# A change to a kernel

A Trainium2 kernel in raw Bass. Each change is traced through the code before it is run; then its result is given, and at the end why.

## The inputs

From the reference program:

~~~python
D_MODEL = 1024
BATCH = 1
SEQ = 512
DEPTH = 2
RET_HEADS = 4
RET_QK_DIM = D_MODEL // RET_HEADS
RET_V_DIM = 2 * RET_QK_DIM
RET_QK_W = RET_HEADS * RET_QK_DIM
RET_V_W = RET_HEADS * RET_V_DIM
RET_CHUNK = 128
ROPE_BASE = 10000.0
SB_HEADS = 16
SB_DIM = 64
SB_W = SB_HEADS * SB_DIM
SB_BLOCK = 128
D_FF = 4 * D_MODEL
N_MOD = 6
EPS = 1e-6
GN_EPS = 1e-5
IN_SPLITS = (RET_QK_W, RET_QK_W, RET_V_W, RET_V_W, SB_W, SB_W, SB_W, D_MODEL, D_MODEL)
IN_W = sum(IN_SPLITS)
kernel_name = "hybrid_retention_stickbreaking_gated_block"
_drawn_inputs = setup_inputs
def setup_inputs(seed: int = 0) -> dict:
    key = jax.random.key(seed)
    ks = jax.random.split(key, 16)
    f32 = jnp.float32
    def w(k, shape, fan_in):
        return jax.random.normal(k, shape, f32) * (fan_in ** -0.5)
    def gain(k, shape):
        return 1.0 + 0.02 * jax.random.normal(k, shape, f32)
    return {
        "x": jax.random.normal(ks[0], (BATCH, SEQ, D_MODEL), f32),
        "c": jax.random.normal(ks[1], (BATCH, D_MODEL), f32),
        "norm_mix_g": gain(ks[2], (DEPTH, D_MODEL)),
        "w_in": w(ks[3], (DEPTH, D_MODEL, IN_W), D_MODEL),
        "w_ret_out": w(ks[4], (DEPTH, RET_V_W, D_MODEL), RET_V_W),
        "w_sb_out": w(ks[5], (DEPTH, SB_W, D_MODEL), SB_W),
        "w_mix_out": w(ks[6], (DEPTH, D_MODEL, D_MODEL), D_MODEL),
        "norm_mlp_g": gain(ks[7], (DEPTH, D_MODEL)),
        "w_up": w(ks[8], (DEPTH, D_MODEL, D_FF), D_MODEL),
        "w_down": w(ks[9], (DEPTH, D_FF, D_MODEL), D_FF),
        "w_ada": w(ks[10], (DEPTH, D_MODEL, N_MOD * D_MODEL), D_MODEL),
        "b_ada": 0.02 * jax.random.normal(ks[11], (DEPTH, N_MOD * D_MODEL), f32),
        "final_g": gain(ks[12], (D_MODEL,)),
    }
def setup_inputs(seed=0):
    import zlib
    import numpy as np
    out = dict(_drawn_inputs(seed))
    spreads = {}
    factors = {'norm_mix_g': 3.283, 'norm_mlp_g': 2.876, 'final_g': 2.878}
    for name, (base, spread) in spreads.items():
        noise = np.random.default_rng([zlib.crc32(name.encode()), seed]).standard_normal(out[name].shape)
        drawn = base * np.exp(spread * noise) if base else spread * noise
        out[name] = __import__('jax').numpy.asarray(drawn.astype(out[name].dtype))
    for name, factor in factors.items():
        out[name] = (out[name] * factor).astype(out[name].dtype)
    return out
~~~

## The kernel

This version passes the check below. Parts that the changes do not touch are left out, as marked.

~~~python
import math
from contextlib import ExitStack
import numpy as np
import concourse.bass as bass
from concourse import mybir
P = 128
D = 1024
SEQ = 512
DEPTH = 2
KT = D // P
TB = SEQ // P
UNIT = 256
IN_W = 11264
RET_HEADS, RET_QK, RET_V = 4, 256, 512
SB_HEADS, SB_DIM = 16, 64
# ... lines 16 to 52 left out
HALF = SEQ // 2
HALVES = (slice(0, HALF), slice(HALF, SEQ))
# ... lines 55 to 64 left out
PAIRS = KT // 2
T1, T2, T3, T4 = range(4)
# ... lines 67 to 71 left out
    layer, at = divmod(2 * pair + unit, LAYER_UNITS)
# ... lines 73 to 82 left out
        self.eng, self.sem, self.base, self.count = eng, sem, 0, 0
# ... lines 84 to 91 left out
def hybrid_trunk(nc, x, c, norm_mix_g, w_in, w_ret_out, w_sb_out, w_mix_out, norm_mlp_g,
# ... lines 93 to 98 left out
    with ctx:
        def sb(name, shape, dt=f32):
            return ctx.enter_context(nc.sbuf_tensor(name, shape, dt))
        def sem(name):
            return ctx.enter_context(nc.semaphore(name))
# ... lines 104 to 107 left out
        y_hi = sb("y_hi", [P, KT, SEQ], f32r)
        y_lo = sb("y_lo", [P, KT, SEQ], f32r)
        first_y = nc.alloc_sbuf_tensor_at("first_y", [P, 2, KT, SEQ], f32, offset=y_base)
        ya_base = nc.sbuf_base
        ya = sb("ya", [P, KT, SEQ])
# ... lines 113 to 126 left out
        t_hi = nc.alloc_sbuf_tensor_at("t_hi", [P, 4, PAIRS, HALF], f32r, offset=slab_base)
        t_lo = nc.alloc_sbuf_tensor_at("t_lo", [P, 4, PAIRS, HALF], f32r, offset=work_base + 4 * 2048)
        wx_hi = nc.alloc_sbuf_tensor_at("wx_hi", [P, 2, 3, PAIRS, P], f32r, offset=work_base + 4 * 6144)
        wx_lo = nc.alloc_sbuf_tensor_at("wx_lo", [P, 2, 3, PAIRS, P], f32r, offset=ya_base)
# ... lines 131 to 133 left out
        before = sb("before", [P, P + 1])
# ... lines 135 to 162 left out
        x_tok = ya[:, :, :].rearrange("p a b -> p (a b)").rearrange("p (t d) -> p t d", t=TB)
        qk = part(0, 4, SEQ)
        qk_hi = y_hi[:, 4:8, :]
        v_lo = y_lo[:, 4:8, :]
        g_ret = part(4096, TB, SEQ)
        p_ret = part(P_AT, CAUSAL)
        p_hi = y_hi[:, 4:8, :].rearrange("p a b -> p (a b)")[:, 0:CAUSAL]
# ... lines 170 to 178 left out
        ada_rows = sb("ada_rows", [P, UNIT])
        v_next, v_sb = (part(at, TB, UNIT) for at in (0, 5120))
        terms = part(6144, 2, CAUSAL)
        causal_t, carry_t = slab[:, 0:CAUSAL], slab[:, CAUSAL:2 * CAUSAL]
        logits = slab[:, 2 * CAUSAL:4 * CAUSAL].rearrange("p (a n) -> p a n", a=2)
        gate_t = part(8704, SEQ)
        sg = part(0, KT, SEQ)
        merged_t = part(4096, 2, SEQ)
        relu_t = part(0, 2, SEQ)
        u_t = part(1024, 2, SEQ)
# ... lines 189 to 196 stand in the diff
        proj = ctx.enter_context(nc.psum_tensor("proj", [P, 2, SEQ], f32))
        att = ctx.enter_context(nc.psum_tensor("att", [P, 6, SEQ], f32))
        att_flat = att[:, :, :].rearrange("p b n -> p (b n)")
        at_layer = (part(6144, 2, SEQ), part(7168, SEQ))
        at_mlp = (part(0, 2, SEQ), part(1024, SEQ))
        TAIL_BANKS = (4, 5)
        def chain_bank(q):
            return att[:, q % 2, 0:HALF]
# ... lines 205 to 211 stand in the diff
            return att[:, 2 + g % 2, 0:HALF]
        def tail_late(j):
            return att[:, TAIL_BANKS[j], 0:HALF]
        def turned_out(t, half):
            return att[:, (2, 0)[t - 1] + half, :] if t in (1, 2) else proj[:, half, :]
        def final_ms(t):
# ... lines 218 to 224 left out
        def v_of(t):
            return att[:, 4 + t, :] if t < 2 else proj[:, t - 2, :]
# ... lines 227 to 266 left out
            sem("gate_used"), sem("merged_sum"), sem("merged_half"), sem("merged_ready"))
        u_ready, u_half, u_split = sem("u_ready"), sem("u_half"), sem("u_split")
        y_turned, y_stored, y_stored_dve = (
            sem("y_turned"), sem("y_stored"), sem("y_stored_dve"))
        dve_own, act_own = sem("dve_own"), sem("act_own")
        h_summed, t_made, t_half, t_ready = sem("h_summed"), sem("t_made"), sem("t_half"), sem("t_ready")
# ... lines 273 to 280 stand in the diff
        win_v, wret_v, wsb_v, wmix_v, wup_v, wdown_v, wada_v = map(
            tiles, (w_in, w_ret_out, w_sb_out, w_mix_out, w_up, w_down, w_ada))
        block = ctx.enter_context(nc.Block())
        @block.sync
        def _(sp):
            bias_rows = b_ada.rearrange("l (n p) -> (l n) p", p=P)
# ... lines 287 to 349 left out
        @block.gpsimd
        def _(pool):
# ... lines 352 to 369 left out
            pool.memset(ya[:, :, :], 0.0).then_inc(ya_cleared, 1)
            counted = 0
            def seven_low(layer, unit):
# ... lines 373 to 375 left out
                for k in range(0, KT, 2):
                    ins = pool.tensor_tensor(w_lo[:, 2 * s, k:k + 2, :], w_raw[:, s, k:k + 2, 0:P],
                                             w_hi[:, 2 * s, k:k + 2, :], ALU.subtract)
                ins.then_inc(seven_lo, 1)
                pool.wait_ge(seven_hi, 5 * q + 2)
                for k in range(0, KT, 4):
                    ins = pool.tensor_tensor(w_lo[:, 2 * s + 1, k:k + 4:2, :], sums_31[:, 0, k // 2:k // 2 + 2, :],
                                             w_hi[:, 2 * s + 1, k:k + 4:2, :], ALU.subtract)
                ins.then_inc(seven_lo, 1)
                pool.wait_ge(seven_hi, 5 * q + 3)
                for i in range(0, PAIRS, 2):
                    ins = pool.tensor_tensor(wx_lo[:, s, 0, i:i + 2, :], sums_31[:, 1, i:i + 2, :],
                                             wx_hi[:, s, 0, i:i + 2, :], ALU.subtract)
                ins.then_inc(seven_lo, 1)
                pool.wait_ge(seven_hi, 5 * q + 5)
                for k in range(1, KT, 4):
                    ins = pool.tensor_tensor(w_lo[:, 2 * s + 1, k:k + 3:2, :], w_raw[:, s, k:k + 3:2, P:2 * P],
                                             w_hi[:, 2 * s + 1, k:k + 3:2, :], ALU.subtract)
                ins.then_inc(lo_ready, 4)
            for layer in range(DEPTH):
                for unit, j, ks in low_order(layer):
# ... lines 397 to 403 left out
                    for k in range(ks.start, ks.stop, 2):
                        ins = pool.tensor_tensor(w_lo[:, slot, k:k + 2, :], w_raw[:, s, k:k + 2, P * j:P * (j + 1)],
                                                 w_hi[:, slot, k:k + 2, :], ALU.subtract)
                    ins.then_inc(lo_ready, (ks.stop - ks.start) // KH)
        @block.scalar
        def _(act):
# ... lines 410 to 424 left out
            for k in range(KT):
                if k % 2:
                    act.wait_ge(x_turned, k + 1)
                    act.activation(x_T[:, k, :], att[:, k % 6, :], ACT.Copy).then_inc(x_ready, 1)
# ... lines 429 to 432 left out
            def split_weights(pair, unit, j, part_of=None):
# ... lines 434 to 437 left out
                ins = act.activation(w_hi[:, 2 * s + j, ks, :], w_raw[:, s, ks, P * j:P * (j + 1)], ACT.Copy)
                if part_of != 0:
                    ins.then_inc(hi_ready, 2)
            def split_half(pair, unit, j, kh):
# ... lines 442 to 444 left out
                act.activation(w_hi[:, 2 * s + j, ks, :], w_raw[:, s, ks, P * j:P * (j + 1)],
                               ACT.Copy).then_inc(hi_ready, 1)
            def seven_split(pair, unit, which):
# ... lines 448 to 450 left out
                if which == 0:
                    act.wait_ge(raw_in[s], 16 * (pair + unit // 2 + 1))
                    ins = act.activation(w_hi[:, slot, :, :], w_raw[:, s, :, 0:P], ACT.Copy)
                elif which == 1:
                    act.wait_ge(sums_made, 3 * q + 1)
                    ins = act.activation(w_hi[:, slot + 1, 0:KT:2, :], sums_31[:, 0, :, :], ACT.Copy)
                elif which == 2:
# ... lines 458 to 464 stand in the diff
            def products(pair, unit, j):
                act.wait_ge(proj_done, 2 * plain(pair, unit) + j + 1)
            def added(pair, unit, half):
                act.wait_ge(bank_free[half], plain(pair, unit) + 2)
            def root(n, t):
                rstd = rstd_of(t)
                act.wait_ge(ms_done, 2 * n + t + 1)
                own.link(act.activation(rstd, rstd, ACT.Ln, bias=eps_c[:, :]))
                act.activation(rstd, rstd, ACT.Exp, scale=-0.5).then_inc(rstd_ready, 1)
            def copy_rows(i):
                act.wait_ge(rows_done, i + 1)
                cols = P * FIRST_PIECES[i][2]
                act.activation(row_sum[:, i % 2, 0:cols], att[:, 4 + i % 2, 0:cols], ACT.Copy).then_inc(rows_copied, 1)
            def final_root(t):
                act.wait_ge(ms_done, 4 * DEPTH + t + 1)
                own.link(act.activation(final_ms(t), final_ms(t), ACT.Ln, bias=eps_c[:, :]))
                act.activation(ret_rstd[:, 2 * t:2 * t + 2].rearrange("p (a b) -> p a b", b=1), final_ms(t),
                               ACT.Exp, scale=-0.5).then_inc(rstd_ready, 1)
                act.wait_ge(rstd_ready, 4 * DEPTH + t + 1)
            def store_second(t, turned):
                act.wait_ge(y_turned, turned)
                act.activation(x_tok[:, t, SEQ:2 * SEQ], turned_out(t, 1), ACT.Copy,
                               scale=final_rstd(t)).then_inc(y_stored, 1)
# ... lines 488 to 500 left out
            def first_root():
                act.wait_ge(ms_done, 2)
                own.link(act.activation(att[:, 0, :], att[:, 0, :], ACT.Ln, bias=eps_c[:, :]))
                act.activation(att[:, 0, :], att[:, 0, :], ACT.Exp, scale=-0.5).then_inc(rstd_ready, 2)
            def first_high(k):
# ... lines 506 to 510 left out
                else:
                    act.activation(h_hi[:, k, :], x_rooted[:, k - 4, :], ACT.Identity,
                                   bias=n_shift[:, k:k + 1], scale=n_scale[:, k:k + 1]).then_inc(h_half, 2)
# ... lines 514 to 560 left out
            def copy_ada(layer, i, batch):
                act.wait_ge(ada_added, 6 * layer + 3 * i + batch + 1)
                act.activation(ada_rows[:, :], att[:, ADA_BANK, 0:UNIT], ACT.Copy).then_inc(ada_copied, 1)
# ... lines 564 to 567 left out
            for layer in range(DEPTH):
# ... lines 569 to 588 left out
                for i in range(RET_LOOPS):
                    pair = first + RET_PAIRS * i
                    for j in range(2):
# ... lines 592 to 608 left out
                        for n in range(2):
                            act.wait_ge(qk_rotated, 2 * head + n + 1)
                            act.activation(qk_hi[:, 2 * n:2 * n + 2, :], qk[:, 2 * n:2 * n + 2, :],
                                           ACT.Copy).then_inc(qk_half, 1)
# ... lines 613 to 618 left out
                        for t in (2, 3, 0, 1):
                            act.activation(v_hi[:, t, :], v_of(t), ACT.Copy).then_inc(v_half, 1)
                        for half in range(2):
                            split_weights(pair, u + 5, half)
                        for n, j in enumerate((0, 1, 3, 2)):
                            act.wait_ge(probs_made, 4 * head + n + 1)
                            act.activation(p_hi[:, OFF[j]:OFF[j] + WID[j]], p_ret[:, OFF[j]:OFF[j] + WID[j]],
                                           ACT.Copy).then_inc(probs_half, 1)
                        for n in range(4):
                            if n == 2:
                                act.preload_act_table_set(EXP_LN)
                                act.wait_ge(moments_ready, head + 1)
                                own.link(act.activation(ret_rstd[:, :], moments[:, :, 1], ACT.Ln, bias=gn_eps_c[:, :],
                                                        scale=1.0 / RET_V))
                                act.activation(ret_rstd[:, :], ret_rstd[:, :], ACT.Exp,
                                               scale=-0.5).then_inc(ret_rstd_ready, 1)
                            unit, half = u + 4 + n // 2, n % 2
                            products(pair, unit, half)
                            act.activation(g_ret[:, n, :], proj[:, half, :], ACT.Sigmoid).then_inc(sig_ready, 1)
# ... lines 638 to 645 left out
                def store_k(pair, unit, half):
                    products(pair, unit, half)
                    act.activation(k_hi[:, half, :], proj[:, half, :], ACT.Copy).then_inc(k_half, 1)
                def store_q(pair, unit, half):
                    products(pair, unit, half)
                    act.activation(q_hi[:, half, :], proj[:, half, :], ACT.Copy,
                                   scale=SB_DIM ** -0.5).then_inc(q_half, 1)
                    split_weights(pair, unit + 2, half)
                def store_v(pair, unit, half, to=v_next):
                    products(pair, unit, half)
                    act.activation(to[:, 2 * half:2 * half + 2, :],
                                   proj[:, half, :].rearrange("p (a n) -> p a n", a=2),
                                   ACT.Copy).then_inc(bank_free[half], 1)
                def gate(pair, unit, half, dst, done):
                    products(pair, unit, half)
                    sigmoid(dst, proj[:, half, :]).then_inc(done, 1)
                    split_weights(pair, unit + 2, half)
                def logs(n):
                    for a in range(2):
                        act.wait_ge(z_done, 2 * n + a + 1)
                        own.link(act.activation(terms[:, a, :], scores_of(a), ACT.Abs))
                        own.link(act.activation(terms[:, a, :], terms[:, a, :], ACT.Exp, scale=-1.0))
# ... lines 668 to 671 left out
                def head_pair_out(n, tile):
                    act.wait_ge(sb_done, n + 1)
                    act.activation(y_hi[:, tile, :], att[:, SB_OUT_BANK:SB_OUT_BANK + 1, :], ACT.Copy).then_inc(sb_half, 1)
# ... lines 675 to 686 left out
                def group(pair, g, at, last):
                    n = 8 * layer + 2 * g
                    logs(n)
                    for half in range(2):
                        act.wait_ge(gate_used, 8 * layer + 2 * g + half + 1)
                        products(pair, at, half)
                        act.activation(gate_t, proj[:, half, :], ACT.Sigmoid).then_inc(bank_free[half], 1)
# ... lines 694 to 712 left out
                    if last:
                        products(pair, at + 2, 0)
                        act.activation(sg[:, 2, :], proj[:, 0, :], ACT.Sigmoid).then_inc(bank_free[0], 1)
                        split_weights(pair, at + 4, 0)
                        products(pair, at + 2, 1)
                        act.activation(sg[:, 3, :], proj[:, 1, :], ACT.Sigmoid).then_inc(bank_free[1], 1)
# ... lines 719 to 739 left out
                for m in range(4):
                    for half in range(2):
                        act.wait_ge(merged_sum, KT * layer + 2 * m + half + 1)
                        act.activation(h_hi[:, 2 * m + half, :], merged_t[:, half, :], ACT.Copy).then_inc(merged_half, 1)
# ... lines 744 to 747 left out
                        split_weights(first, MIX + m + 2, half)
                        added(first, MIX + m, half)
                        square(2 * layer + 1, 2 * m + half, at_mlp)
                norm_tail(2 * layer + 1, first, MIX + 2, at_mlp)
                def split_t(which):
                    act.wait_ge(t_made, 4 * layer + which + 1)
                    act.activation(t_hi[:, which, :, :], t_sum[:, which, :, :], ACT.Copy).then_inc(t_half, 1)
# ... lines 755 to 764 stand in the diff
                        if m < 3:
                            seven_split(pair, at + 1, which)
                        elif which in (0, 4):
                            split_weights(pair, at + 1, which // 4)
                    if m == 0:
                        products(pair - 4, MLP + 7, 1)
# ... lines 771 to 797 stand in the diff
                    for m in range(4):
                        if f >= FIRST_SEVEN:
                            up_seven(pair, f, m)
                            continue
                        for half in range(2):
                            k = 2 * m + half
                            products(pair, MLP + m, half)
                            act.activation(relu_t[:, half, :], proj[:, half, :], ACT.Relu).then_inc(bank_free[half], 1)
                            act.wait_ge(u_ready, KT * (4 * layer + f) + k + 1)
                            act.activation(y_hi[:, k, :], u_t[:, half, :], ACT.Copy).then_inc(u_half, 1)
                            split_weights(pair, MLP + m + 2, half)
                def down(pair, f, last):
                    for m in range(4 if not last else 2 if layer < DEPTH - 1 else 3):
                        for half in range(2):
# ... lines 812 to 816 left out
                            elif not last:
                                for which in ((0,), (1, 2, 3, 4))[half]:
                                    seven_split(pair + 4, MLP, which)
                                if f == FIRST_SEVEN - 1:
                                    for which in ((T1, T2), (T3, T4))[half]:
# ... lines 822 to 840 left out
        @block.tensor
        def _(pe):
# ... lines 843 to 882 left out
            def first_products(ks, js=(0, 1)):
                for j in js:
# ... lines 885 to 887 left out
                    for k in ks:
                        if j == js[0]:
                            pe.wait_ge(h_ready, 2 * (k + 1))
                        for m, (w, a) in enumerate(((w_hi, h_hi), (w_hi, h_lo), (w_lo, h_hi))):
                            last = pe.matmul(proj[:, j, :], w[:, j, k, :], a[:, k, :],
# ... lines 893 to 929 left out
            def turn_ada(layer, i, batch):
                pe.wait_ge(ada_copied, 6 * layer + 3 * i + batch + 1)
                for j in range(2):
                    last = pe.transpose(att[:, ADA_BANK, UNIT + P * j:UNIT + P * (j + 1)],
                                        ada_rows[:, P * j:P * (j + 1)], ident[:, :])
# ... lines 935 to 940 left out
            def half_unit(pair, unit, j, hi, lo, tile_ready=None, between=None, between_at=KT // 2):
# ... lines 942 to 945 left out
                for k in range(KT):
# ... lines 947 to 950 left out
                    for n, (w, a) in enumerate(((w_hi, hi), (w_hi, lo), (w_lo, hi))):
                        last = pe.matmul(proj[:, j, :], w[:, slot, k, :], a[:, k, :],
# ... lines 953 to 1076 left out
            def normed_unit(n, pair, unit, buffers):
                for t in range(2):
                    k0 = 0
                    for step in (1, 1, 1, 1, 1, 1, 1, 1) if t == 0 else (1, 1, 1, 1, 4):
                        for j in range(2):
# ... lines 1082 to 1085 left out
                            for k in range(k0, k0 + step):
                                if j == 0:
                                    pe.wait_ge(h_ready, NORM_STEPS * n + KT * t + k + 1)
                                for m, (w, a) in enumerate(((w_hi, h_hi), (w_hi, h_lo), (w_lo, h_hi))):
                                    last = pe.matmul(proj[:, j, HALVES[t]], w[:, slot, k, :], a[:, k, HALVES[t]],
# ... lines 1091 to 1096 left out
            for layer in range(DEPTH):
                first = layer * LAYER_PAIRS
                for i in range(RET_LOOPS):
# ... lines 1100 to 1151 left out
                    first_unit(pair, 12, y_hi, y_lo, gated_ready, (4, 4))
                    for m in range(1, 4):
                        whole_unit(pair, 12 + m, y_hi, y_lo)
# ... lines 1155 to 1215 left out
                for m in range(6):
                    hi, lo, unit = (y_hi, y_lo, SB_OUT + m) if m < 4 else (h_hi, h_lo, SB_OUT + m)
# ... lines 1218 to 1222 left out
                def half_product(n, w, at, rows, bank, begins, ends):
                    for i in range(PAIRS):
                        for j, (b, a) in enumerate(((0, 0), (0, 1), (1, 0))):
                            last = pe.matmul(bank, w[b][at(i)], rows[a](i), start=begins and i == j == 0,
                                             stop=ends and i == PAIRS - 1 and j == 2, skip_group_check=True)
                    last.then_inc(made[n], 1)
                wx, wide, t = (wx_hi, wx_lo), (w_hi, w_lo), (t_hi, t_lo)
                def h_block(odd, tokens):
                    return [lambda i, h=h: h[:, 2 * i + odd, HALVES[tokens]] for h in (h_hi, h_lo)]
                def t_block(which):
                    return [lambda i, x=x: x[:, which, i, :] for x in t]
                def in_slot(slot, odd):
                    return lambda i: (slice(None), slot, 2 * i + odd, slice(None))
                def in_extra(s, n):
                    return lambda i: (slice(None), s, n, i, slice(None))
                def fourth(pair, f, m):
                    q, s = seven(layer, f, m), m % 2
                    pe.wait_ge(lo_ready, 8 * pair + 4 * (MLP + m) + 4 + LO_CREDIT)
                    pe.wait_ge(joined_22, q + 1)
                    half_product(4, wide, in_slot(2 * s + 1, 1), t_block(T4), chain_bank(q), False, True)
# ... lines 1243 to 1256 stand in the diff
                    pe.wait_ge(sums_lo, q + 1)
                    pe.wait_ge(first_copied, q + 1)
# ... lines 1259 to 1266 stand in the diff
                def quarter(pair, f):
                    for m in range(4):
                        if m == f == 0:
                            normed_unit(2 * layer + 1, pair, MLP, at_mlp)
                        elif f < FIRST_SEVEN:
                            whole_unit(pair, MLP + m, h_hi, h_lo)
                        else:
                            up_seven(pair, f, m)
                    for m in range(4 if f < QUARTERS - 1 else 2 if layer < DEPTH - 1 else 3):
                        for half in range(2):
                            begins = m == half == 0
                            half_unit(pair, MLP + 4 + m, half, y_hi, y_lo,
                                      (lambda k: pe.wait_ge(u_split, KT * (4 * layer + f) + k + 1)) if begins else None,
# ... lines 1280 to 1283 left out
                if layer < DEPTH - 1:
                    tail_units(2 * layer + 2, first + 4 * (QUARTERS - 1), MLP + 6, y_hi, y_lo, at_layer)
                else:
                    final_unit(first + 4 * (QUARTERS - 1), MLP + 7, y_hi, y_lo, at_layer)
# ... lines 1288 to 1299 left out
        @block.vector
        def _(dve):
# ... lines 1302 to 1316 left out
            dve.tensor_tensor(c_act[:, :], c_act[:, :], vecs[:, 0, :], ALU.mult).then_inc(c_ready, 1)
            def add_square(n, k, buffers):
                if 1 <= k <= KT - 2:
# ... lines 1320 to 1323 left out
                    dve.tensor_tensor(sq_sum, sq[:, 0, :] if k == 1 else sq_sum, sq[:, k % 2, :],
                                      ALU.add).then_inc(sq_used, 2 if k in (1, 6) else 1)
            def add_last_square(n, t, buffers):
# ... lines 1327 to 1329 left out
                dve.tensor_tensor(sq_sum, sq_sum, buffers[0][:, 0, HALVES[t]], ALU.add).then_inc(sq_used, 1)
# ... lines 1331 to 1333 left out
            def weigh_rows(acc, raw, done):
                own.link(dve.tensor_scalar(acc, raw[:, 0, :], c_act[:, 0:1], None, ALU.mult))
                for k in range(1, KT):
                    ins = dve.scalar_tensor_tensor(acc, raw[:, k, :], c_act[:, k:k + 1], acc, ALU.mult, ALU.add)
# ... lines 1338 to 1348 left out
            def take_first(i):
# ... lines 1350 to 1352 left out
                if which == 0:
                    ins = dve.tensor_tensor(n_shift[:, cols], att[:, 1, cols], mod[:, cols], ALU.add)
                else:
                    scale = slice(KT + tile, KT + tile + n)
                    own.link(dve.scalar_tensor_tensor(mod[:, scale], att[:, 1, scale], 1.0, mod[:, scale], ALU.add, ALU.add))
                    ins = dve.tensor_tensor(n_scale[:, cols], mod[:, scale], vecs[:, 1, cols], ALU.mult)
                ins.then_inc(first_taken, 1)
                dve.wait_ge(first_taken, i + 1)
            def first_scale(k):
# ... lines 1362 to 1365 left out
                dve.scalar_tensor_tensor(att[:, 2 + k % 2, :], x_T[:, k, :], n_scale[:, k:k + 1], att[:, 0, :],
                                         ALU.mult, ALU.mult).then_inc(x_normed, 2)
            def first_low(k):
                dve.wait_ge(h_half, 2 * (k + 1))
                dve.scalar_tensor_tensor(h_lo[:, k, :], att[:, 2 + k % 2, :], n_shift[:, k:k + 1], h_hi[:, k, :],
                                         ALU.add, ALU.subtract).then_inc(h_ready, 2)
            def first_rooted(k):
                dve.tensor_tensor(x_rooted[:, k - 4, :], x_T[:, k, :], att[:, 0, :], ALU.mult).then_inc(x_normed, 2)
            def first_whole(k):
                if k >= 6:
                    dve.wait_ge(h_ready, 2 * (k - 1))
                own.mark(dve.tensor_scalar(att[:, 2 + k % 2, :], x_rooted[:, k - 4, :], n_scale[:, k:k + 1],
                                           n_shift[:, k:k + 1], ALU.mult, ALU.add))
            def first_rest(k):
                own.settle()
                dve.wait_ge(h_half, 2 * (k + 1))
                dve.tensor_tensor(h_lo[:, k, :], att[:, 2 + k % 2, :], h_hi[:, k, :], ALU.subtract).then_inc(h_ready, 2)
# ... lines 1383 to 1401 left out
            def scale_and_shift(layer, which):
# ... lines 1403 to 1405 left out
                own.mark(dve.scalar_tensor_tensor(n_scale[:, ds(KT * n, KT)], mod[:, ds(shift + KT, KT)], 1.0,
                                                  gain[:, ds(layer * KT, KT)], ALU.add, ALU.mult))
# ... lines 1408 to 1411 left out
            def take_ada(layer, i, batch):
# ... lines 1413 to 1417 left out
                ins = dve.tensor_tensor(cols, cols, turned, ALU.add)
# ... lines 1419 to 1430 left out
            def add_tail(n, j, t, pair, unit, gate_col):
# ... lines 1432 to 1435 left out
                else:
                    products(pair, unit, j)
                    dve.scalar_tensor_tensor(x, tail_late(j), gate, x, ALU.mult, ALU.add).then_inc(tail_added, 1)
            def scale_step(n, g):
# ... lines 1440 to 1444 left out
                dve.scalar_tensor_tensor(scaled(g), x_T[:, k, HALVES[t]], n_scale[:, ds(KT * n + k, 1)],
                                         rstd_of(t), ALU.mult, ALU.mult).then_inc(x_normed, 1)
            def low_step(n, g):
                k, t = g % KT, g // KT
                dve.wait_ge(h_half, NORM_STEPS * n + g + 1)
                dve.scalar_tensor_tensor(h_lo[:, k, HALVES[t]], scaled(g), n_shift[:, ds(KT * n + k, 1)],
                                         h_hi[:, k, HALVES[t]], ALU.add, ALU.subtract).then_inc(h_ready, 1)
            def add_part_square(n, k, t, buffers):
# ... lines 1453 to 1455 left out
                dve.tensor_tensor(sq_sum, sq_sum, buffers[0][:, k % 2, HALVES[t]], ALU.add).then_inc(sq_used, 1)
# ... lines 1457 to 1501 left out
            def apply_gain(k, cols):
                dve.tensor_scalar(y_T[:, k, cols], x_T[:, k, cols], vecs[:, 5, k:k + 1], None,
                                  ALU.mult).then_inc(x_normed, 1)
            def store_first(t, turned):
                dve.wait_ge(y_turned, turned)
                dve.tensor_scalar(x_tok[:, t, 0:SEQ], turned_out(t, 0), final_rstd(t), None,
                                  ALU.mult).then_inc(y_stored_dve, 1)
# ... lines 1509 to 1530 left out
            for layer in range(DEPTH):
                first = layer * LAYER_PAIRS
                dve.sem_inc(ada_summed, ADA_CREDIT)
                for i in range(RET_LOOPS):
                    pair = first + RET_PAIRS * i
                    for h in range(2):
# ... lines 1537 to 1543 left out
                        for n in range(2):
# ... lines 1545 to 1555 left out
                            dve.tensor_tensor(b, b, rot_too, ALU.add).then_inc(qk_rotated, 1)
# ... lines 1557 to 1559 left out
                        for n in range(2):
                            dve.wait_ge(qk_half, 2 * head + n + 1)
                            dve.tensor_tensor(qk_lo[:, 2 * n:2 * n + 2, :], qk[:, 2 * n:2 * n + 2, :],
                                              qk_hi[:, 2 * n:2 * n + 2, :], ALU.subtract).then_inc(qk_ready, 1)
# ... lines 1564 to 1570 left out
                        for j in (0, 1, 3, 2):
                            dve.tensor_tensor(p_ret[:, OFF[j]:OFF[j] + WID[j]], att_flat[:, OFF[j]:OFF[j] + WID[j]],
                                              decay_t[:, 0:WID[j]], ALU.mult).then_inc(probs_made, 1)
# ... lines 1574 to 1594 left out
                        own.mark(dve.tensor_tensor(mean_diff[:, :], stats[:, :, 1], stats[:, :, 4], ALU.subtract))
                        own.mark(dve.tensor_tensor(moments[:, :, 0], stats[:, :, 1], stats[:, :, 4], ALU.add))
                        own.link(dve.tensor_tensor(moments[:, :, 1], stats[:, :, 2], stats[:, :, 5], ALU.add))
                        own.link(dve.scalar_tensor_tensor(mean_diff[:, :], mean_diff[:, :], RET_V / 4.0,
                                                          mean_diff[:, :], ALU.mult, ALU.mult))
                        own.link(dve.tensor_scalar(moments[:, :, 0], moments[:, :, 0], 0.5, None, ALU.mult))
                        dve.tensor_tensor(moments[:, :, 1], moments[:, :, 1], mean_diff[:, :],
                                          ALU.add).then_inc(moments_ready, 1)
                        dve.wait_ge(ret_rstd_ready, head + 1)
                        for t in range(TB):
                            dve.tensor_scalar(qk[:, t, :], att[:, RET_BANKS[t], :], moments[:, t, 0:1],
                                              ret_rstd[:, t:t + 1], ALU.subtract, ALU.mult).then_inc(ret_normed, 1)
# ... lines 1607 to 1610 left out
                        for e in range(4):
# ... lines 1612 to 1615 left out
                            own.link(dve.tensor_tensor(gated_t, g_ret[:, e, :], att[:, TURNED_BANKS[e], :], ALU.mult))
                            own.link(dve.tensor_copy(y_hi[:, 4 * h + e, :], gated_t))
                            dve.tensor_tensor(y_lo[:, 4 * h + e, :], gated_t, y_hi[:, 4 * h + e, :],
                                              ALU.subtract).then_inc(ret_gated, 1)
                            dve.wait_ge(ret_gated, 4 * head + e + 1)
                    for m in range(4):
                        for half in range(2):
                            products(pair, 12 + m, half)
                            k = 2 * m + half
                            free(dve.tensor_tensor(ya[:, k, :], ya[:, k, :], proj[:, half, :], ALU.add), half)
# ... lines 1626 to 1636 left out
                def log_weights(n, a):
                    dve.wait_ge(log_ready, 2 * n + a + 1)
                    own.link(dve.scalar_tensor_tensor(terms[:, a, :], scores_of(a), 0.0, terms[:, a, :],
                                                      ALU.max, ALU.add))
                    own.link(dve.tensor_tensor_scan(logits[:, a, ::-1], carry_t[:, ::-1], terms[:, a, ::-1],
                                                    0.0, ALU.mult, ALU.add))
                    dve.tensor_tensor(logits[:, a, :], scores_of(a), logits[:, a, :],
                                      ALU.subtract).then_inc(logits_ready, 1)
# ... lines 1645 to 1647 left out
                def low_output(n, tile):
                    dve.wait_ge(sb_half, n + 1)
                    dve.tensor_tensor(y_lo[:, tile, :], att[:, SB_OUT_BANK:SB_OUT_BANK + 1, :], y_hi[:, tile, :],
                                      ALU.subtract).then_inc(sb_ready, 1)
                def low_k(n):
                    dve.wait_ge(k_half, n + 1)
                    free(dve.tensor_tensor(k_lo[:, n % 2, :], proj[:, n % 2, :], k_hi[:, n % 2, :],
                                           ALU.subtract), n % 2)
                def low_q(n):
                    dve.wait_ge(q_half, n + 1)
                    free(dve.scalar_tensor_tensor(q_lo[:, n % 2, :], proj[:, n % 2, :], SB_DIM ** -0.5,
                                                  q_hi[:, n % 2, :], ALU.mult, ALU.subtract), n % 2)
# ... lines 1660 to 1672 left out
                def group(pair, g, at, last):
                    n = 8 * layer + 2 * g
                    for half in range(2):
                        log_weights(n, half)
                        taken(pair, at, half)
                        dve.tensor_tensor(ya[:, ds(2 * g + half, 1), :], ya[:, ds(2 * g + half, 1), :],
                                          gate_t.rearrange("p (a n) -> p a n", a=1), ALU.mult).then_inc(gate_used, 1)
# ... lines 1680 to 1701 left out
                for m in range(6):
                    for half in range(2):
                        k = 2 * (m % 4) + half
                        if m < 4:
                            products(first, SB_OUT + m, half)
                            free(dve.tensor_tensor(merged_t[:, half, :], proj[:, half, :], sg[:, k, :], ALU.mult), half)
                            taken(first, SB_OUT + m, half)
                            dve.tensor_tensor(merged_t[:, half, :], merged_t[:, half, :], ya[:, k, :],
                                              ALU.add).then_inc(merged_sum, 1)
                            dve.wait_ge(merged_half, KT * layer + k + 1)
                            dve.tensor_tensor(h_lo[:, k, :], merged_t[:, half, :], h_hi[:, k, :],
                                              ALU.subtract).then_inc(merged_ready, 1)
# ... lines 1714 to 1717 left out
                def sum_h(i):
                    dve.tensor_tensor(ya[:, 2 * i:2 * i + 2, :], h_hi[:, 2 * i:2 * i + 2, :], h_lo[:, 2 * i:2 * i + 2, :],
                                      ALU.add).then_inc(h_summed, 1)
                def sum_t(which):
                    b11, b12, b21, b22 = (ya[:, odd:KT:2, HALVES[tokens]] for odd in range(2) for tokens in range(2))
                    t = [t_sum[:, n, :, :] for n in range(4)]
                    if which == T1:
                        dve.wait_ge(h_summed, PAIRS * (layer + 1))
                        ins = dve.tensor_tensor(t[T1], b11, b12, ALU.subtract)
                    elif which == T2:
                        dve.wait_ge(t_made, 4 * layer + 1)
                        ins = dve.tensor_tensor(t[T2], b22, t[T1], ALU.add)
                    elif which == T3:
                        ins = dve.tensor_tensor(t[T3], b22, b12, ALU.subtract)
                    else:
                        dve.wait_ge(t_made, 4 * layer + 2)
                        ins = dve.tensor_tensor(t[T4], t[T2], b21, ALU.subtract)
                    ins.then_inc(t_made, 1)
                def low_t(which):
                    dve.wait_ge(t_half, 4 * layer + which + 1)
                    dve.tensor_tensor(t_lo[:, which, :, :], t_sum[:, which, :, :], t_hi[:, which, :, :],
                                      ALU.subtract).then_inc(t_ready, 1)
                def sum_weights(pair, f, m):
                    q, s, block = seven(layer, f, m), m % 2, raw_block(m % 2)
                    dve.wait_ge(raw_in[s], 16 * (pair + (MLP + m) // 2 + 1))
                    if q > 0:
                        dve.wait_ge(seven_lo, 3 * q)
# ... lines 1745 to 1798 stand in the diff
                        low_u(f, 2 * m + 1)
                def quarter(pair, f, last):
                    for m in range(4):
                        if f >= FIRST_SEVEN:
                            up_seven(pair, f, m)
                            continue
                        for half in range(2):
# ... lines 1806 to 1808 left out
                            dve.tensor_tensor(u_t[:, half, :], relu_t[:, half, :], relu_t[:, half, :],
                                              ALU.mult).then_inc(u_ready, 1)
                            dve.wait_ge(u_half, n + 1)
                            dve.tensor_tensor(y_lo[:, k, :], u_t[:, half, :], y_hi[:, k, :],
                                              ALU.subtract).then_inc(u_split, 1)
                    for m in range(4 if not last else 2 if layer < DEPTH - 1 else 3):
                        for half in range(2):
# ... lines 1816 to 1819 left out
                            if f == FIRST_SEVEN - 1:
                                for i in ((0, 1), (2, 3))[half] if m == 0 else ():
                                    sum_h(i)
                                for which in ((T1, T2), (T3, T4))[half] if m == 1 else ():
# ... lines 1824 to 1828 left out
                            if f == FIRST_SEVEN - 1 and k in (5, 6):
                                for which in ((T1, T2), (T3, T4))[k - 5]:
                                    low_t(which)
                            if last and layer < DEPTH - 1:
                                dve.memset(ya[:, 2 * k, :], 0.0)
                                dve.memset(ya[:, 2 * k + 1, :], 0.0)
# ... lines 1835 to 1869 left out
~~~

## The check

Each version is built for the chip and then run in the instruction-level simulator with its race detector on. The run must end, and the outputs must be finite and agree with the reference within bounds. A version can fail by a data race, a semaphore race, a deadlock, NaN or inf, wrong values, a read of memory that it has not written, or a refusal by the build. The simulator fills memory that was never written with NaN and refuses most reads of bytes that still belong to an earlier tile.

## Change 1, to the kernel above

~~~diff
--- before.py
+++ after.py
@@ -189,8 +189,7 @@
         y_T = part(2048, KT, SEQ)
         t_sum = part(2048, 4, PAIRS, HALF)
         sums_31 = slab[:, 4 * PAIRS * HALF:4 * PAIRS * HALF + 2 * PAIRS * P].rearrange("p (a i n) -> p a i n", a=2, i=PAIRS)
-        sums_24 = ya[:, 6:8, :].rearrange("p a n -> p (a n)").rearrange("p (a i n) -> p a i n", a=2, i=PAIRS)
-        fifth = ada_rows
+        fifth = relu_t[:, 1, 0:HALF]
         def raw_block(s):
             return w_raw[:, s, :, :].rearrange("p k n -> p (k n)").rearrange("p (i q n) -> p q i n", i=PAIRS, q=4)
         A11, A21, A12, A22 = range(4)
@@ -205,7 +204,11 @@
         def second_bank(q):
             return att[:, 2 + q % 2, 0:HALF]
         def fifth_bank(q):
-            return att[:, 4 + q % 2, 0:HALF]
+            return att[:, 2 + q % 2, HALF:SEQ]
+        def u_bank(k):
+            return att[:, 4 + k % 2, :]
+        def sums_24(m):
+            return (att[:, 4:6, :] if m == 0 else proj[:, :, :]).rearrange("p a (i n) -> p a i n", i=PAIRS)
         def rstd_of(t):
             return att[:, t, 0:HALF]
         def scaled(g):
@@ -273,8 +276,8 @@
         sums_made, seven_hi, seven_lo, sums_lo = (
             sem("sums_made"), sem("seven_hi"), sem("seven_lo"), sem("sums_lo"))
         made = [None] + [sem(f"made{n}") for n in range(1, 8)]
-        first_copied, sixth_copied, fifth_copied, chain_copied = (
-            sem("first_copied"), sem("sixth_copied"), sem("fifth_copied"), sem("chain_copied"))
+        first_copied, sixth_copied, fifth_copied = sem("first_copied"), sem("sixth_copied"), sem("fifth_copied")
+        u_relued = sem("u_relued")
         joined_11, joined_12, joined_22 = sem("joined_11"), sem("joined_12"), sem("joined_22")
         def tiles(w):
             return w.rearrange("l (k p) n -> p l k n", p=P)
@@ -458,7 +461,7 @@
                     ins = act.activation(wx_hi[:, s, 0, :, :], sums_31[:, 1, :, :], ACT.Copy)
                 elif which == 3:
                     act.wait_ge(sums_made, 3 * q + 3)
-                    ins = act.activation(wx_hi[:, s, 1:3, :, :], sums_24, ACT.Copy)
+                    ins = act.activation(wx_hi[:, s, 1:3, :, :], sums_24(m), ACT.Copy)
                 else:
                     ins = act.activation(w_hi[:, slot + 1, 1:KT:2, :], w_raw[:, s, 1:KT:2, P:2 * P], ACT.Copy)
                 ins.then_inc(seven_hi, 1)
@@ -755,10 +758,11 @@
                 def high_u(f, k):
                     n = KT * (4 * layer + f) + k
                     act.wait_ge(u_ready, n + 1)
-                    act.activation(y_hi[:, k, :], u_t[:, k % 2, :], ACT.Copy).then_inc(u_half, 1)
-                def take_chain(q):
+                    act.activation(y_hi[:, k, :], u_bank(k), ACT.Copy).then_inc(u_half, 1)
+                def relu_second(q):
                     act.wait_ge(made[4], q + 1)
-                    act.activation(relu_t[:, 1, 0:HALF], chain_bank(q), ACT.Copy).then_inc(chain_copied, 1)
+                    act.wait_ge(joined_22, q + 1)
+                    act.activation(u_t[:, 1, :], att[:, q % 2, :], ACT.Relu, scale=-1.0).then_inc(u_relued, 1)
                 def up_seven(pair, f, m):
                     q, at = seven(layer, f, m), MLP + m
                     def ahead(which):
@@ -771,27 +775,36 @@
                     else:
                         act.wait_ge(made[7], q)
                     ahead(0)
+                    if m > 0:
+                        high_u(f, 2 * m - 2)
                     act.wait_ge(made[1], q + 1)
+                    if m > 0:
+                        act.wait_ge(joined_11, q)
                     act.activation(relu_t[:, 0, 0:HALF], chain_bank(q), ACT.Copy).then_inc(first_copied, 1)
                     ahead(1)
                     act.wait_ge(made[5], q + 1)
                     if m > 0:
                         act.wait_ge(joined_22, q)
-                    act.activation(fifth[:, :], fifth_bank(q), ACT.Copy).then_inc(fifth_copied, 1)
+                    act.activation(fifth, fifth_bank(q), ACT.Copy).then_inc(fifth_copied, 1)
                     ahead(2)
+                    if m > 0:
+                        relu_second(q - 1)
                     ahead(3)
-                    if m > 0:
-                        take_chain(q - 1)
                     ahead(4)
                     act.wait_ge(made[6], q + 1)
+                    if m > 0:
+                        act.wait_ge(joined_12, q)
                     act.activation(relu_t[:, 0, HALF:SEQ], chain_bank(q), ACT.Copy).then_inc(sixth_copied, 1)
                     if m > 0:
                         high_u(f, 2 * m - 1)
-                    high_u(f, 2 * m)
+                    act.wait_ge(joined_12, q + 1)
+                    act.wait_ge(joined_11, q + 1)
+                    act.activation(u_t[:, 0, :], att[:, 2 + q % 2, :], ACT.Relu).then_inc(u_relued, 1)
                     if m == 3:
+                        high_u(f, 2 * m)
                         act.wait_ge(made[7], q + 1)
                         split_weights(pair, at + 2, 0)
-                        take_chain(q)
+                        relu_second(q)
                         high_u(f, 2 * m + 1)
                         split_weights(pair, at + 2, 1)
                 def up(pair, f):
@@ -1243,14 +1256,12 @@
                 def up_seven(pair, f, m):
                     q, s = seven(layer, f, m), m % 2
                     pe.wait_ge(seven_lo, 3 * q + 1)
-                    if q >= 2:
-                        pe.wait_ge(chain_copied, q - 1)
+                    if m >= 2:
+                        pe.wait_ge(u_ready, KT * (4 * layer + f) + 2 * m - 2)
                     half_product(1, wide, in_slot(2 * s, 0), h_block(0, 0), chain_bank(q), True, False)
                     if f == FIRST_SEVEN and m == 0:
                         pe.wait_ge(t_ready, 4 * layer + 4)
                     pe.wait_ge(seven_lo, 3 * q + 3)
-                    if q >= 2:
-                        pe.wait_ge(joined_12, q - 1)
                     half_product(5, wx, in_extra(s, 0), t_block(T1), fifth_bank(q), True, False)
                     if m > 0:
                         fourth(pair, f, m - 1)
@@ -1259,8 +1270,6 @@
                     half_product(6, wx, in_extra(s, 1), t_block(T2), chain_bank(q), False, False)
                     pe.wait_ge(fifth_copied, q + 1)
                     half_product(3, wx, in_extra(s, 2), h_block(1, 1), fifth_bank(q), False, True)
-                    if q >= 2:
-                        pe.wait_ge(joined_11, q - 1)
                     half_product(2, wide, in_slot(2 * s, 1), h_block(1, 0), second_bank(q), True, True)
                     pe.wait_ge(sixth_copied, q + 1)
                     half_product(7, wide, in_slot(2 * s + 1, 0), t_block(T3), chain_bank(q), False, False)
@@ -1745,54 +1754,54 @@
                     dve.tensor_tensor(sums_31, block[:, A21:A21 + 1, :, :].to_broadcast([P, 2, PAIRS, P]),
                                       block[:, A11:A22 + 1:3, :, :], ALU.add).then_inc(sums_made, 1)
                     dve.wait_ge(sums_made, 3 * q + 1)
-                    dve.scalar_tensor_tensor(sums_24[:, 0, :, :], block[:, A11, :, :], -1.0, sums_31[:, 1, :, :],
+                    dve.scalar_tensor_tensor(sums_24(m)[:, 0, :, :], block[:, A11, :, :], -1.0, sums_31[:, 1, :, :],
                                              ALU.mult, ALU.subtract).then_inc(sums_made, 1)
                     dve.wait_ge(sums_made, 3 * q + 2)
-                    dve.tensor_tensor(sums_24[:, 1, :, :], block[:, A12, :, :], sums_24[:, 0, :, :],
+                    dve.tensor_tensor(sums_24(m)[:, 1, :, :], block[:, A12, :, :], sums_24(m)[:, 0, :, :],
                                       ALU.subtract).then_inc(sums_made, 1)
                 def low_sums(f, m):
                     q, s = seven(layer, f, m), m % 2
                     dve.wait_ge(seven_hi, 5 * q + 4)
-                    dve.tensor_tensor(wx_lo[:, s, 1:3, :, :], sums_24, wx_hi[:, s, 1:3, :, :],
+                    dve.tensor_tensor(wx_lo[:, s, 1:3, :, :], sums_24(m), wx_hi[:, s, 1:3, :, :],
                                       ALU.subtract).then_inc(sums_lo, 1)
                 def low_u(f, k):
                     dve.wait_ge(u_half, KT * (4 * layer + f) + k + 1)
-                    dve.tensor_tensor(y_lo[:, k, :], u_t[:, k % 2, :], y_hi[:, k, :], ALU.subtract).then_inc(u_split, 1)
-                def square_u(j, bound):
-                    dve.scalar_tensor_tensor(u_t[:, j, :], relu_t[:, j, :], 0.0, relu_t[:, j, :], bound,
+                    dve.tensor_tensor(y_lo[:, k, :], u_bank(k), y_hi[:, k, :], ALU.subtract).then_inc(u_split, 1)
+                def square_first(q):
+                    dve.wait_ge(u_relued, 2 * q + 1)
+                    dve.tensor_tensor(u_bank(0), u_t[:, 0, :], att[:, 2 + q % 2, :], ALU.mult).then_inc(u_ready, 1)
+                def square_second(q):
+                    dve.wait_ge(u_relued, 2 * q + 2)
+                    dve.scalar_tensor_tensor(u_bank(1), u_t[:, 1, :], -1.0, att[:, q % 2, :], ALU.mult,
                                              ALU.mult).then_inc(u_ready, 1)
                 def join_22(q):
                     dve.wait_ge(made[7], q + 1)
                     dve.wait_ge(fifth_copied, q + 1)
-                    dve.tensor_tensor(relu_t[:, 1, HALF:SEQ], fifth[:, :], chain_bank(q), ALU.add).then_inc(joined_22, 1)
-                def square_second(q):
-                    dve.wait_ge(chain_copied, q + 1)
-                    dve.wait_ge(joined_22, q + 1)
-                    square_u(1, ALU.min)
+                    dve.tensor_tensor(att[:, q % 2, HALF:SEQ], fifth, chain_bank(q), ALU.add).then_inc(joined_22, 1)
                 def up_seven(pair, f, m):
                     q = seven(layer, f, m)
                     if m > 0:
+                        square_first(q - 1)
                         join_22(q - 1)
-                        low_u(f, 2 * m - 2)
                     if m < 3:
                         sum_weights(pair, f, m + 1)
+                    if m > 0:
+                        low_u(f, 2 * m - 2)
+                        square_second(q - 1)
+                    if m < 3:
                         low_sums(f, m + 1)
-                    if m > 0:
-                        square_second(q - 1)
                     dve.wait_ge(made[3], q + 1)
                     dve.wait_ge(sixth_copied, q + 1)
-                    dve.tensor_tensor(relu_t[:, 0, HALF:SEQ], relu_t[:, 0, HALF:SEQ], fifth_bank(q),
+                    dve.tensor_tensor(fifth_bank(q), relu_t[:, 0, HALF:SEQ], fifth_bank(q),
                                       ALU.add).then_inc(joined_12, 1)
                     if m > 0:
                         low_u(f, 2 * m - 1)
                     dve.wait_ge(made[2], q + 1)
                     dve.wait_ge(first_copied, q + 1)
-                    dve.tensor_tensor(relu_t[:, 0, 0:HALF], relu_t[:, 0, 0:HALF], second_bank(q),
+                    dve.tensor_tensor(second_bank(q), relu_t[:, 0, 0:HALF], second_bank(q),
                                       ALU.add).then_inc(joined_11, 1)
-                    dve.wait_ge(joined_12, q + 1)
-                    dve.wait_ge(joined_11, q + 1)
-                    square_u(0, ALU.max)
                     if m == 3:
+                        square_first(q)
                         join_22(q)
                         low_u(f, 2 * m)
                         square_second(q)
~~~

### Trace

1. The diff, hunk by hunk.
- `sums_24` moves from `ya[:, 6:8]` to PSUM: `att[:, 4:6, :]` for m == 0, otherwise `proj`. `fifth` moves from `ada_rows` to `relu_t[:, 1, 0:HALF]`.
- `fifth_bank(q)` moves from bank 4+q%2 to bank 2+q%2, columns HALF:SEQ. `u_bank(k)` is new, in att bank 4+k%2.
- `chain_copied` goes and `u_relued` comes.
- ScalarE: `sums_24(m)`, `high_u` from `u_bank`, `relu_second`, relu of `att[:, 2+q%2, :]`, extra waits on `joined_11` and `joined_12`.
- TensorE: the waits on `chain_copied`, `joined_12` and `joined_11` go; a `u_ready` wait comes for m >= 2.
- VectorE: joins write in PSUM, squares write `u_bank`, and the order is changed.

2. Operand rules. Does a VectorE instruction take two PSUM tensors? `sums_24(m)[:, 0]` is made from two SBUF inputs, and `[:, 1]` reads one PSUM input. `low_sums`, `low_u`, both squares and all three joins each read one PSUM and one SBUF tensor. All PSUM writes are f32. GpSimd's subtracts read `sums_31`, `w_raw`, `w_hi` and `wx_hi` only and write `w_lo` and `wx_lo`, so they never meet PSUM. Shapes: `p a (i n)` with i=4 gives n=128, matching [P,2,4,128]. The binding of `m` inside `seven_split` is in left-out lines.

3. Values. The first square is relu(x)*x. The second is (relu(-x) * -1) * x = relu(-x)^2, which agrees with the old `min` form. Nothing changes numerically here.

4. Space reuse in SBUF. `relu_t` is words 0..1023 of the work area, `u_t` 1024..2047, `t_sum` starts at 2048. Is `fifth` overwritten before `join_22(q-1)` reads it? For m > 0 ScalarE waits `joined_22 >= q` first; at m=0 the preceding quarter's `relu_second` already waited for it. `relu_t[:, 0, 0:HALF]` is guarded by `joined_11 >= q`, its other half by `joined_12 >= q`. `u_t[:, 0]` is rewritten after `joined_12 >= q+1`, which VectorE issues after `square_first(q-1)`. These close.

5. `sums_24` in PSUM. Trip m=0: VectorE writes proj for m+1=1, after its own adds of the preceding down part. m=1 writes proj for 2 after `low_sums` for 1, which waited `seven_hi >= 5*q+4`, that is, ScalarE's read. m=2 likewise for 3. The down part's PE writes to proj follow `sums_lo >= q+1` in `up_seven` m=3. For m=0 of the next quarter the sums sit in banks 4,5 after the last `low_u`, and `square_first` at m=1 overwrites bank 4 after `low_sums`. Whether `ADA_BANK` is busy in those banks during the down part is in left-out lines.

6. Bank reuse by TensorE. Product 1 at m=2 writes bank q%2, last read by `square_second(q-2)`. The wait is `KT * (...) + 2`, met only after both squares of q-2. At m=3 it is +4, the squares of m=1. At m=0 and 1 the old users are from the last quarter, closed by the `u_split` waits of the down part. The same wait covers product 5 into bank 2+q%2.

7. Deadlock, middle trip m=1 (q=1). VectorE: `square_first(0)` needs `u_relued >= 1`, issued by ScalarE at the end of m=0; then `join_22(0)` needs `made[7] >= 1`. ScalarE: `high_u(0)` needs that square, then first copy, fifth copy, `relu_second(0)` needs `made[4] >= 1`. TensorE: `fourth` follows product 5 and needs `joined_22 >= 1`. VectorE: `low_u(0)`, `square_second(0)` needs `u_relued >= 2`, then `low_sums` needs the `ahead(3)` that follows. Then sixth copy, join_12, `low_u(1)`, join_11, relu. Last trip m=3: relu, `square_first`, `high_u(6)`, `join_22`, `fourth`, `relu_second`, `low_u(6)`, `square_second`. No cycle. `u_relued` comes from ScalarE alone, in the order 2q+1, 2q+2, so each wait has one meaning.

8. Accumulation bits in shared banks. Product 5 starts the fifth half with first_mm, product 3 adds with begins False, and product 2 then begins the second half of the same bank. The Trainium skill's PSUM page says first_mm clears the bits of the whole 2 KiB bank while keeping data. Product 3 is finished with its group before product 2 starts, so no partial sum is lost. `join_22` writes columns HALF:SEQ of the chain bank and product 4 adds only in 0:HALF, whose bits remain set.

9. Simultaneous access in shared banks. For q=0 both `second_bank(0)` and `fifth_bank(0)` are att bank 2. TensorE issues:
`half_product(3, ..., fifth_bank(q), False, True)`
`half_product(2, ..., second_bank(q), True, True)`
with no wait between them in the new text. VectorE runs `dve.wait_ge(made[3], q + 1)` and `dve.wait_ge(sixth_copied, q + 1)`, then reads and writes `fifth_bank(q)`. Does anything hold it until product 2 ends? `made[2]` is waited only later, before join_11. `sixth_copied` depends on `made[6]`, and product 6 is issued before product 3. Nothing on TensorE waits for `joined_12` before product 2.

10. So product 2's twelve matmuls into bank 2, columns 0:256, on all 128 partitions, are unordered with the VectorE read and write of bank 2, columns 256:512. Before the change these were banks 2+q%2 and 4+q%2, and the overlap was harmless. The PSUM page says any two engines on one bank and quadrant at once raise `PSUM_COLLISION`, disjoint columns included. Timing favours overlap: the sixth copy can run during product 3, so join_12 can start as product 2 begins. It recurs on every seven-product unit, in bank 3 for odd q.

11. The other shared banks. `join_22(q)` is on bank q%2 after `made[7]`, and product 4 there waits `joined_22`. The relu of bank 2+q%2 waits `joined_11`, hence `made[2]`. The fifth copy precedes product 3 through `fifth_copied`. ScalarE on bank 4 and VectorE on bank 5 are different banks. Only the pair in step 10 is open.

12. Forecast. Values, bits, reuse and wait order hold on the printed lines. The one fault is the unordered pair join_12 against product 2 in one PSUM bank, first at q=0. The bytes are disjoint, so the remaining doubt is whether the checker works by bank; the check's wording counts bank conflicts. A data race is expected.

Verdict before the run: it fails with a data race (chance of passing: 19 in 100).

### Result

The version failed with a data race.

~~~text
PsumBankConflict: PSUM bank conflict (core 0): DVE READ(att) and the earlier PE WRITE(att) both use PSUM bank 4, partitions 0-31, and nothing orders them: the earlier instruction is PE instruction #4499 and engine DVE is only synchronized with PE instructions through #4487.
Prior Instruction I-10209 :  PE Matmult out=[dt.float32@att_set+1024:[[3072, 128], [1, 256]]] in=[dt.float32r@h_hi_set+3584:[[4096, 128], [1, 256]], dt.float32r@w_lo_set+896:[[4096, 128], [1, 128]]] start_tensor_calc=False stop_tensor_calc=True tile_size=(128, 128) tile_position=(0, 0)  update:S[made2]++1
Current Instruction I-20102 : DVE TensorTensor wait:S[sixth_copied]>=1 out=[dt.float32@att_set+1280:[[3072, 128], [1, 256]]] in=[dt.float32@work_set+256:[[9216, 128], [1, 256]], dt.float32@att_set+1280:[[3072, 128], [1, 256]]] op=AluOpType.add  update:S[joined_12]++1
~~~

## Trying a fix

Steps 9 and 10 found this pair. PE #4499 ends product 2 at `att_set+1024`, twelve matmuls past #4487, the end of product 3; `made[3]` covers only the latter. DVE's join_12 touches `att_set+1280`, the same bank. The join needs `made[2]` first.

~~~diff
--- before.py
+++ after.py
@@ -1792,4 +1792,5 @@
                         low_sums(f, m + 1)
                     dve.wait_ge(made[3], q + 1)
+                    dve.wait_ge(made[2], q + 1)
                     dve.wait_ge(sixth_copied, q + 1)
                     dve.tensor_tensor(fifth_bank(q), relu_t[:, 0, HALF:SEQ], fifth_bank(q),
@@ -1797,5 +1798,4 @@
                     if m > 0:
                         low_u(f, 2 * m - 1)
-                    dve.wait_ge(made[2], q + 1)
                     dve.wait_ge(first_copied, q + 1)
                     dve.tensor_tensor(second_bank(q), relu_t[:, 0, 0:HALF], second_bank(q),
~~~

Product 2 now completes before join_12 reads or writes its bank, for either parity of q. TensorE issues product 2 directly after product 3 without waiting for either join, so the moved wait closes no cycle, and join_11 stays behind the same count. The values are unchanged. The remaining risk is a hidden conflict on banks 4 and 5 or `proj`, whose use in the down part rests partly on left-out lines. A pass is likelier than not. Chance of passing: 76 in 100.

The patched version passed the check.

The run confirms that waiting for `made[2]` before join_12 closes the fault, and no hidden bank conflict appeared; the patched version was not run on a chip. It is a cure. It gives up the overlap of join_12 with product 2, which one shared bank cannot allow, and keeps the rest of the change. The kept `made[3]` wait is now redundant, since TensorE issues product 3 first and its matmuls complete in order.

## Why change 1 failed

The deciding rule is that two engines may not access one PSUM bank in the same quadrant at once, even at disjoint columns. It comes from the message and from the PSUM page of the Trainium skill. On a chip the harm comes where the two accesses overlap in time: status 1004, wrong reads, mostly dropped VectorE writes. Before the change, separate banks (`4 + q % 2` against `2 + q % 2`) protected the same order.

The trace in hindsight. Steps 9 and 10 decided it and hold. One clause of step 12 is false: it says that the check's wording counts bank conflicts, but the printed check names a data race and never mentions banks. The doubt there, whether the checker works by bank, is settled: it does. Step 5 left `ADA_BANK` open and step 2 the binding of `m`, both in left-out lines; the patched version keeps both uses and passed. The failing run stopped at q=0, so the conflict in bank 3 for odd q was never shown by a run; the moved wait covers both parities.

To carry over. When a change moves a PSUM tile into the other half of a bank already in use, list every TensorE write to that bank and check that each VectorE or ScalarE access is ordered against all of them, even where the columns are disjoint.
